# A change to a kernel

A Trainium2 kernel in Tile. Each change is traced through the code before it is run; then its result is given, and at the end why.

## The inputs

From the reference program:

~~~python
D_MODEL = 1024
BATCH = 1
SEQ = 1024
DEPTH = 2
N_META = 16
Q_BLOCK = 128
ROPE_THETA = 10000.0
EPS = 1e-6
MLA_NOPE_DIM = 128
MLA_ROPE_DIM = 64
MLA_V_DIM = 128
MLA_QK_DIM = MLA_NOPE_DIM + MLA_ROPE_DIM
MLA_HEADS = (D_MODEL // 2) // MLA_V_DIM
MLA_Q_RANK = D_MODEL // 4
MLA_KV_RANK = D_MODEL // 8
DIFF_HEAD_DIM = 64
DIFF_V_DIM = 2 * DIFF_HEAD_DIM
DIFF_HEADS = (D_MODEL // 2) // DIFF_V_DIM
MLA_OUT = MLA_HEADS * MLA_V_DIM
DIFF_OUT = DIFF_HEADS * DIFF_V_DIM
MIX_WIDTH = MLA_OUT + DIFF_OUT
IN_SIZES = (MLA_Q_RANK, MLA_KV_RANK, MLA_ROPE_DIM,
            DIFF_HEADS * 2 * DIFF_HEAD_DIM, DIFF_HEADS * 2 * DIFF_HEAD_DIM, DIFF_OUT)
IN_WIDTH = sum(IN_SIZES)
D_FF = -(-8 * D_MODEL // (3 * 256)) * 256
kernel_name = 'hymba_mla_diffattn_swiglu'
_drawn_inputs = setup_inputs
def setup_inputs(seed: int = 0) -> dict:
    key = jax.random.key(seed)
    ks = jax.random.split(key, 24)
    f32 = jnp.float32
    def w(k, shape, fan_in):
        return jax.random.normal(k, shape, f32) * (fan_in ** -0.5)
    def gain(k, shape):
        return 1.0 + 0.02 * jax.random.normal(k, shape, f32)
    return {
        'x': jax.random.normal(ks[0], (BATCH, SEQ, D_MODEL), f32),
        'meta_tokens': jax.random.normal(ks[1], (N_META, D_MODEL), f32),
        'attn_norm': gain(ks[2], (DEPTH, D_MODEL)),
        'w_in': w(ks[3], (DEPTH, D_MODEL, IN_WIDTH), D_MODEL),
        'mla_q_a_norm': gain(ks[4], (DEPTH, MLA_Q_RANK)),
        'w_q_up': w(ks[5], (DEPTH, MLA_Q_RANK, MLA_HEADS * MLA_QK_DIM), MLA_Q_RANK),
        'mla_kv_a_norm': gain(ks[6], (DEPTH, MLA_KV_RANK)),
        'w_kv_up': w(ks[7], (DEPTH, MLA_KV_RANK, MLA_HEADS * (MLA_NOPE_DIM + MLA_V_DIM)), MLA_KV_RANK),
        'mla_q_norm': gain(ks[8], (DEPTH, MLA_QK_DIM)),
        'mla_k_norm': gain(ks[9], (DEPTH, MLA_QK_DIM)),
        'diff_q_norm': gain(ks[10], (DEPTH, DIFF_HEAD_DIM)),
        'diff_k_norm': gain(ks[11], (DEPTH, DIFF_HEAD_DIM)),
        'lambda_q1': 0.1 * jax.random.normal(ks[12], (DEPTH, DIFF_HEAD_DIM), f32),
        'lambda_k1': 0.1 * jax.random.normal(ks[13], (DEPTH, DIFF_HEAD_DIM), f32),
        'lambda_q2': 0.1 * jax.random.normal(ks[14], (DEPTH, DIFF_HEAD_DIM), f32),
        'lambda_k2': 0.1 * jax.random.normal(ks[15], (DEPTH, DIFF_HEAD_DIM), f32),
        'diff_subln': gain(ks[16], (DEPTH, DIFF_V_DIM)),
        'w_o': w(ks[17], (DEPTH, MIX_WIDTH, D_MODEL), MIX_WIDTH),
        'ffn_norm': gain(ks[18], (DEPTH, D_MODEL)),
        'w_gate_up': w(ks[19], (DEPTH, D_MODEL, 2 * D_FF), D_MODEL),
        'w_down': w(ks[20], (DEPTH, D_FF, D_MODEL), D_FF),
    }
def setup_inputs(seed=0):
    import zlib
    import numpy as np
    out = dict(_drawn_inputs(seed))
    spreads = {}
    factors = {'mla_q_a_norm': 8.0,
     'mla_kv_a_norm': 8.0,
     'mla_q_norm': 8.0,
     'mla_k_norm': 8.0,
     'diff_q_norm': 3.907,
     'diff_k_norm': 4.256,
     'diff_subln': 3.709,
     'ffn_norm': 3.155}
    for name, (base, spread) in spreads.items():
        noise = np.random.default_rng([zlib.crc32(name.encode()), seed]).standard_normal(out[name].shape)
        drawn = base * np.exp(spread * noise) if base else spread * noise
        out[name] = __import__('jax').numpy.asarray(drawn.astype(out[name].dtype))
    for name, factor in factors.items():
        out[name] = (out[name] * factor).astype(out[name].dtype)
    return out
~~~

## The kernel

This version passes the check below. Parts that the changes do not touch are left out, as marked.

~~~python
import math
from contextlib import ExitStack
import concourse.bass as bass
import concourse.tile as tile
from concourse import mybir
from concourse._compat import with_exitstack
F32 = mybir.dt.float32
F32R = mybir.dt.float32r
BF16 = mybir.dt.bfloat16
I32 = mybir.dt.int32
AF = mybir.ActivationFunctionType
ALU = mybir.AluOpType
AX = mybir.AxisListType
PSUM = bass.MemoryType.PSUM
P = 128
D = 1024
NC = D // P
DEPTH = 2
SEQ = 1024
NMETA = 16
T = SEQ + NMETA
# ... lines 22 to 24 left out
HD = 64
NOPE = 128
QRANK = 256
KVRANK = 128
# ... lines 29 to 39 left out
WB = 7
CHAIN = -1000
RAWB = 3
# ... lines 43 to 55 left out
DRB = 4
# ... lines 57 to 64 left out
LATE = 3000
# ... lines 66 to 156 left out
class PoolW:
    def __init__(self, rec, cm, name, bufs):
        self.rec, self.cm, self.name, self.bufs = rec, cm, name, bufs
# ... lines 160 to 164 left out
    def tile(self, shape, dtype, tag=None, name=None, bufs=None):
        return self.rec.tile(self.pool, self.name, self.bufs, shape, dtype, tag=tag, name=name, bufs=bufs)
class Recorder:
# ... lines 168 to 173 left out
        self.ops, self.tiles, self.bias = [], {}, 0
# ... lines 175 to 178 left out
    def engine(self, eng):
        rec = self
# ... lines 181 to 184 left out
    def tile(self, pool, pname, pbufs, shape, dtype, tag=None, name=None, bufs=None):
        kw = {"name": name}
        if tag is not None:
            kw["tag"] = tag
        if bufs is not None:
            kw["bufs"] = bufs
        t = pool.tile(shape, dtype, **kw)
        key = (pname, tag or name)
        self.tiles[t.tensor.name] = {"key": key, "bufs": bufs or pbufs, "acc": [], "seq": None, "psum": bass.MemoryType.PSUM in str(t.space).upper()}
        return t
# ... lines 195 to 239 left out
    def cost(eng, name, outs, ins, kw):
# ... lines 241 to 245 left out
        if eng == "tensor":
# ... lines 247 to 251 left out
            if d.endswith("float32"):
                return max(130, 1.75 * n) + (190 if ins[0].shape[0] < 32 < n else 0), 200
            return 60, 200
        if eng == "scalar":
# ... lines 256 to 258 left out
            c += 93 * sum(1 for k in ("bias", "scale") if hasattr(kw.get(k), "ap"))
# ... lines 260 to 262 left out
        if eng == "vector":
# ... lines 264 to 268 left out
            ptr = sum(1 for a in ins[1:] if name.startswith(("tensor_scalar", "scalar_tensor")) and a.shape[-1] == 1)
            return 62 + (0.52 if fast else 1.04) * n + 68 * min(ptr, 1), 150
        if eng == "gpsimd":
# ... lines 272 to 275 left out
            if name == "tensor_scalar":
                return 150 + 0.84 * n + (93 if ins[1:] and ins[1].shape[-1] == 1 else 0), 150
# ... lines 278 to 280 left out
    def transfer(args, kw):
        o = kw["out"] if "out" in kw else args[0]
        b = 1
        for s in o.shape:
            b *= s
        return b * 4 / (360.0 if o.shape[-1] >= 128 else 180.0 if o.shape[-1] >= 64 else 90.0 if o.shape[-1] >= 32 else 9.0)
    def plan(self, bias):
# ... lines 288 to 290 left out
        for nm, t in self.tiles.items():
            if t.get("all"):
                if t["seq"] is None:
                    by_tag.setdefault(t["key"], []).append(nm)
                else:
                    held[t["key"]] = held.get(t["key"], 0) + 1
        seq = {nm: k for q in by_tag.values() for k, nm in enumerate(q)}
# ... lines 298 to 301 left out
        prio = [o.prio + bias.get(o.cls, 0) for o in ops]
# ... lines 303 to 306 left out
        free, port = dict(self.free), dict(self.port)
        dma_free, load = self.dma_free, self.load
        order, got = [], set()
        def try_alloc(i):
            for nm in ops[i].allocs:
# ... lines 312 to 319 left out
                ready[i] = max(ready[i], st["free"].pop(0))
# ... lines 321 to 333 left out
        for i, o in enumerate(ops):
# ... lines 335 to 337 left out
        while done < len(ops):
# ... lines 339 to 371 left out
            order.append((t, o, end, lat0))
# ... lines 373 to 381 left out
            for nm, n in o.names:
                u = users.get(nm)
                if u:
                    u[1] = max(u[1], end + lat0)
                    u[0] -= n
                    if u[0] == 0:
                        k = self.tiles[nm]["key"]
                        if k in state:
                            state[k]["free"].append(u[1])
                            kick(k)
        return max(free.values()), order, (free, port, dma_free, load)
    def flush(self):
        for o in self.ops:
            for p in o.preds.values():
                p.succ.append(o)
            two = {"tensor", "scalar"} <= {p.eng for p in o.preds.values()}
            o.pre = {"vector": 100 if two else 25, "scalar": 40, "gpsimd": 15, "tensor": 40 if o.name == "transpose" else 0}.get(o.eng, 0)
# ... lines 399 to 418 left out
def trunk_kernel(ctx: ExitStack, tc: tile.TileContext, x, meta_tokens, attn_norm, w_in, qa_norm, w_q_up,
                 kva_norm, w_kv_up, mq_norm, mk_norm, dq_norm, dk_norm, lq1, lk1, lq2, lk2, subln, w_o,
                 ffn_norm, w_gu, w_down, rope, out):
    nc = tc.nc
    rec = Recorder(nc, lambda a: isinstance(a, bass.AP))
    A, V, G, PE = rec.engine("scalar"), rec.engine("vector"), rec.engine("gpsimd"), rec.engine("tensor")
    dma = rec.engine("sync").dma_start
    def pool(name, bufs=1, space=None, side=None):
# ... lines 427 to 431 left out
        return PoolW(rec, tc.tile_pool(name=name, bufs=bufs, **kw), name, bufs)
# ... lines 433 to 436 left out
    G.affine_select(out=maskf, in_=maskf, pattern=[[-1, P]], compare_op=ALU.not_equal, fill=1.0,
                    base=0, channel_multiplier=1)
    identr = const.tile([P, P], F32R, name="ident")
    G.tensor_copy(identr, maskf)
    ident = r32(identr)
# ... lines 442 to 444 left out
    G.affine_select(out=maskf, in_=maskf, pattern=[[-1, P]], compare_op=ALU.is_ge, fill=NEG,
                    base=0, channel_multiplier=1)
    maskb = const.tile([P, P], BF16, name="maskb")
    G.tensor_copy(maskb, maskf)
    ones = const.tile([P, 2], F32, name="ones")
    G.memset(ones, 1.0)
    def col(name, src, n):
        t = const.tile([P, n], F32, name=name)
        dma(out=t, in_=src.rearrange("(c p) -> p c", p=P))
        return t
    def acopy(o, i, scale=None):
        if scale is None:
            A.activation(o, i, AF.Copy)
        else:
            A.activation(o, i, AF.Copy, scale=scale)
    def split(hi, lo, src, scale=None, eng=A):
        if eng is G:
            G.tensor_scalar(hi, src, scale, 1.0, ALU.mult, ALU.mult)
        else:
            acopy(hi, src, scale)
        if scale is None:
            V.tensor_sub(lo, src, r32(hi))
        else:
            V.scalar_tensor_tensor(lo, src, scale, r32(hi), ALU.mult, ALU.subtract)
    def rsqrt(pl, y, m, n, eng=None, tag="rs"):
        eng = eng or V
        t = pl.tile([P, n], F32, tag=tag + "t", name=tag + "t")[:m.shape[0]]
# ... lines 472 to 482 left out
    def rsqrt_exp(pl, y, m, n, eng, tag="rs"):
        t = pl.tile([P, n], F32, tag=tag + "t", name=tag + "t")[:m.shape[0]]
        A.activation(t, m, AF.Ln)
        A.activation(y, t, AF.Exp, scale=-0.5)
        eng.tensor_mul(t, y, y)
        eng.tensor_mul(t, t, m)
        eng.tensor_scalar(t, t, -0.5, 1.5, ALU.mult, ALU.add)
        eng.tensor_mul(y, y, t)
    def mm3(*sums):
        n = len(sums[0][1])
        for k in range(n):
            for ps, terms in sums:
                ah, al, bh, bl = terms[k]
                PE.matmul(ps, lhsT=ah, rhs=bh, start=k == 0, stop=False)
                PE.matmul(ps, lhsT=ah, rhs=bl, start=False, stop=False)
                PE.matmul(ps, lhsT=al, rhs=bh, start=False, stop=k == n - 1)
    def mm_meta(ps, mt, w, cols):
        wh, wl = w
        for c in range(NC):
            for k in ((0, 1) if c < NC - 1 else (1, 0)):
                if k == 0:
                    PE.matmul(ps[0:48, cols], lhsT=mt[:, c], rhs=wh[c][:, cols], start=c == 0, stop=c == NC - 1)
                else:
                    PE.matmul(ps[0:NMETA, cols], lhsT=mt[:, c, 0:NMETA], rhs=wl[c][:, cols], start=False, stop=False)
    def meta_sum(o, ps, cols):
        if cols.start:
            G.memset(o[:NMETA, 0:cols.start], 0.0)
# ... lines 510 to 542 stand in the diff
        ssc = lp.tile([P, NT, 3], F32, name=f"ssc{l}")
        for t in (rh, rh2, ssh, ssc):
            G.memset(t, 1.0)
# ... lines 546 to 552 stand in the diff
            V.tensor_scalar_add(nlam_all[:, l:l + 1], nlam_all[:, l:l + 1], -(0.8 - 0.6 * math.exp(-0.3 * l)))
    spill = ctx.enter_context(pool("spill", space=bass.MemoryType.DRAM))
    hsctx = ctx.enter_context(ExitStack())
    hsp = hsctx.enter_context(pool("hs0", side="left"))
    xh = hsp.tile([P, NC, T], F32R, name="hh")
    xl = hsp.tile([P, NC, T], F32R, name="hl")
    hh, hT = [xh[:, c] for c in range(NC)], [xl[:, c] for c in range(NC)]
    def first_weights(l, hd, c):
        return w_in[l, c * P:(c + 1) * P, QRANK + KVRANK + HD:QRANK + KVRANK + HD + 1536].rearrange(
            "p (i n) -> p i n", i=3)[:, :, hd * P:(hd + 1) * P]
    odp = ctx.enter_context(pool("od", bufs=4, side="right"))
    w_next, norm_next = {}, []
    def input_norm(pl, pc, tl, acc, nx):
        for t in tl:
            t0, m = tok(t)
            PE.matmul(pc[:m, t:t + 1], lhsT=acc[:, t0:t0 + m], rhs=ones[:, 0:1], start=True, stop=True)
        a_, b_ = tl[0], tl[-1] + 1
        ss, r_ = nx["ssh"], nx["rh"][:, a_:b_]
        if a_ == 0:
            V.tensor_scalar(ss[:NMETA, 0:1], pc[:NMETA, 0:1], 1.0 / D, EPS, ALU.mult, ALU.add)
        f_ = max(a_, 1)
        V.tensor_scalar(ss[:, f_:b_], pc[:, f_:b_], 1.0 / D, EPS, ALU.mult, ALU.add)
        rsqrt(pl, r_, ss[:, a_:b_], b_ - a_, tag="rn")
        V.tensor_mul(nx["rh2"][:, a_:b_], r_, r_)
    for l in range(DEPTH):
        last = l == DEPTH - 1
        g_attn, g_ffn, g_qa, g_kva, g_qk, g_sub, nlam, rh, rh2, ssh, ssc = (lps[l][k] for k in (
            "g_attn", "g_ffn", "g_qa", "g_kva", "g_qk", "g_sub", "nlam", "rh", "rh2", "ssh", "ssc"))
# ... lines 581 to 584 left out
        def rope_tables(pl, srcs, load=dma, gbias=0):
            cg = pl.tile([P, NT, 2, HD], F32, name="cg")
            sg = pl.tile([P, NT, 2, HD], F32, name="sg")
# ... lines 588 to 590 left out
            for i, src in enumerate(srcs):
                gb = pl.tile([P, 1, HD], F32, name=f"gb{i}")
                rec.bias += gbias
                dma(out=gb[:, 0, :], in_=src.partition_broadcast(P))
                rec.bias -= gbias
                V.tensor_mul(cg[:, :, i, :], cg[:, :, 1, :], gb[:, 0:1, :].to_broadcast([P, NT, HD]))
                V.tensor_mul(sg[:, :, i, :], sg[:, :, 1, :], gb[:, 0:1, :].to_broadcast([P, NT, HD]))
            return cg, sg
        def psum(cx, nm, s, x_, t, v, k_=0):
            return [cx.enter_context(pool(f"{nm}{k}{l}", bufs=n, space=PSUM)) for k, n in
                    (("psS", s), ("psX", x_), ("psT", t), ("psV", v)) + ((("psK", k_),) if k_ else ())]
        wk = {}
# ... lines 603 to 610 left out
        def scores(pi, nm, score_mms, sc, nmaps):
            c0, cn, tiles = PAIRS[pi]
            pp = wk["p"]
            probs = []
            rzs = wk["small"].tile([P, 3, 2], F32, tag="rz", name="rz", bufs=4)
            if nmaps == 2 and tiles[0] == 0:
                G.memset(rzs[:, 0], 1.0)
            for t in tiles:
                if t == 0 and last:
                    continue
                t0, rows = tok(t)
                nk = t0 + rows
# ... lines 623 to 631 left out
                zz = wk["small"].tile([P, 2, 3], F32, tag="zz", name="zz", bufs=4)
                for m in range(nmaps):
                    pm = pp.tile([P, T], F32, tag="pm", name=f"pm{nm}")
                    nb = wk["small"].tile([P, 4], F32, tag="nb", name="nb", bufs=4)
                    ex = []
                    for ti, (k0, n) in enumerate(cuts):
                        s = psS.tile([P, 512], F32, tag="s", name=f"s{nm}")
                        nn = 192 if 16 < n < 192 else n
                        mms = score_mms(m, qo, rows, k0, nn)
                        diag = k0 + n == nk
                        for i, (a_, b_) in enumerate(mms):
                            if nn == 16:
                                a_, b_ = r32(a_), r32(b_)
                            PE.matmul(s[:rows, 0:nn], lhsT=a_, rhs=b_, start=i == 0, stop=(not diag) and i == len(mms) - 1)
                        if diag:
                            PE.matmul(s[:rows, n - rows:n], lhsT=identb[:rows, :rows], rhs=maskb[:rows, :rows],
                                      start=False, stop=True)
                        V.tensor_reduce(nb[:rows, ti:ti + 1], s[:rows, 0:n], AX.X, ALU.max, negate=True)
                        ex.append((ti, k0, n, s))
                    nc_ = len(cuts)
                    if nc_ > 2:
                        V.tensor_reduce(nb[:rows, 0:1], nb[:rows, 0:nc_ - 1], AX.X, ALU.min)
                    if nc_ > 1:
                        V.scalar_tensor_tensor(nb[:rows, 3:4], nb[:rows, 0:1], nb[:rows, nc_ - 1:nc_], sc(m, t)[:rows], ALU.min, ALU.mult)
                    else:
                        V.tensor_mul(nb[:rows, 3:4], nb[:rows, 0:1], sc(m, t)[:rows])
                    for (ti, k0, n, s) in ex:
                        A.activation(pm[:rows, k0:k0 + n], s[:rows, 0:n], AF.Exp, bias=nb[:rows, 3:4],
                                     scale=sc(m, t)[:rows], accum_out=zz[:rows, m, ti:ti + 1])
                    probs.append((t, rows, qo, nk, m, pm))
                if len(cuts) > 1:
                    zs = wk["small"].tile([P, 2], F32, tag="zs", name="zs", bufs=4)
                    V.tensor_reduce(zs[:rows, 0:nmaps], zz[:rows, 0:nmaps, 0:len(cuts)], AX.X, ALU.add)
                    zs = zs[:rows, 0:nmaps]
                else:
                    zs = zz[:rows, 0:nmaps, 0]
                rz = rzs[:rows, t - tiles[0], 0:nmaps]
                V.reciprocal(rz, zs)
                if nmaps == 1:
                    pm = probs[-1][5]
                    G.tensor_scalar(pm[:rows, 0:nk], pm[:rows, 0:nk], rz, 1.0, ALU.mult, ALU.mult)
                else:
                    p0, p1 = probs[-2][5], probs[-1][5]
                    cf = wk["small"].tile([P, 1], F32, tag="cf", name="cf", bufs=2)
                    V.scalar_tensor_tensor(cf[:rows], zs[:, 0:1], nlam[:rows], rz[:, 1:2], ALU.mult, ALU.mult)
                    V.scalar_tensor_tensor(p0[:rows, 0:nk], p1[:rows, 0:nk], cf[:rows, 0:1], p0[:rows, 0:nk], ALU.mult, ALU.add)
                    probs.pop()
            return (probs, rzs) if nmaps == 2 else probs
        def values(pi, nm, probs, vt, token_major):
            c0 = PAIRS[pi][0]
            po = psV.tile([P, 512], F32, tag="v", name=f"po{nm}")
            for i, (t, rows, qo, nk, m, pm) in enumerate(probs):
                blocks = [(0, NMETA, 0)] + [(NMETA + P * b, P, b + 1) for b in range(t)]
                for g in range(0, t + 1, 4):
                    grp = blocks[g:g + 4]
                    pst = psT.tile([P, 512], F32, tag="t", name=f"pt{nm}")
                    ph = wk["pt"].tile([P, 512], F32, tag="ph", name=f"ph{nm}")
                    w = min(nk, P)
                    for gi, (k0, kn, vi) in enumerate(grp):
                        PE.transpose(pst[:w, gi * rows:gi * rows + rows], pm[:rows, k0:k0 + w], ident[:rows, :rows])
                    acopy(ph[:w, 0:len(grp) * rows], pst[:w, 0:len(grp) * rows])
                    for gi, (k0, kn, vi) in enumerate(grp):
                        p_ = ph[:w, gi * rows:gi * rows + rows]
                        if token_major:
                            PE.matmul(po[:rows, i * P:i * P + P], lhsT=p_, rhs=vt[:w, vi, :], start=vi == 0, stop=vi == t)
                        else:
                            PE.matmul(po[:, qo:qo + rows], lhsT=vt[:w, vi, :], rhs=p_, start=vi == 0, stop=vi == t)
            return po
        def compressed_norms(pl, pi, eng):
# ... lines 701 to 703 left out
            V.tensor_mul(sp, sp, rh2[:, ts_, None].to_broadcast([P, nt, 3]))
            m3 = pl.tile([P, 3, 3], F32, tag="m3", name="m3")[:, 0:nt]
            V.tensor_scalar(m3[:, :, 0:1], sp[:, :, 0:1], 1.0 / QRANK, EPS, ALU.mult, ALU.add)
            V.tensor_scalar(m3[:, :, 1:3], sp[:, :, 1:3], 1.0 / KVRANK, EPS, ALU.mult, ALU.add)
            rsqrt(pl, fp.rearrange("p a b -> p (a b)"), m3.rearrange("p a b -> p (a b)"), nt * 3, eng, tag="rc")
            eng.tensor_mul(fp, fp, rh[:, ts_, None].to_broadcast([P, nt, 3]))
            eng.tensor_mul(fc2[:, ts_], fp, fp)
        def early(k, wt, xt, raw_tile):
            for cs in (slice(0, 512), slice(512, D)):
                raw = raw_tile()
                dma(out=raw, in_=w_o[l, (HEADS + k) * P:(HEADS + k + 1) * P, cs])
                split(wt[0][:, cs], wt[1][:, cs], raw)
            split(xt[0][:, base:], xt[1][:, base:], oTd[k][:, base:])
        def early_out(wt, xt, pp, tag, cols, add):
            for c in cols:
                cs = slice(c * P, (c + 1) * P)
                for s0, n in DCH:
                    ps = pp.tile([P, 512], F32, tag=tag, name="pe")[:, 0:n]
                    mm3((ps, [(wt[0][:, cs], wt[1][:, cs], xt[0][:, s0:s0 + n], xt[1][:, s0:s0 + n])]))
                    add(c, h[:, c, s0:s0 + n], ps)
        rec.nc.scalar.preload_act_table_set("natural_log_exp_and_others")
        with ExitStack() as dctx:
            psS, psX, psT, psV, *psK = psum(dctx, "d", *DPS)
            wk["p"] = dctx.enter_context(pool(f"dp{l}", bufs=6, side="right"))
            wk["pt"] = dctx.enter_context(pool(f"dpt{l}", bufs=2, side="right"))
            wk["small"] = dctx.enter_context(pool(f"dsm{l}", bufs=3, side="right"))
# ... lines 730 to 732 left out
            xp = dctx.enter_context(pool(f"dx{l}", bufs=2, side="right"))
            wp = dctx.enter_context(pool(f"dw{l}", side="right"))
            sm = wk["small"]
            scr = hpool.tile([P, NC * T], F32R, tag="h", name="scr")
# ... lines 737 to 743 left out
            AW = QRANK + KVRANK + HD
            mt = tp.tile([P, NC, 48], F32R, name="mt")
            def meta_parts():
                for c in range(NC):
                    A.activation(mt[:, c, 0:NMETA], r32(hh[c])[:, 0:NMETA], AF.Copy)
                    V.tensor_copy(mt[:, c, NMETA:].rearrange("p (k n) -> p k n", k=2),
                                  r32(hT[c])[:, None, 0:NMETA].to_broadcast([P, 2, NMETA]))
            cdr = spill.tile([P, 2, 3, T], F32, name=f"c{l}")
            hds = spill.tile([P, NC, T], F32, name=f"hs{l}")
            def residual(c):
                for a_, b_ in ((0, 400), (400, 784), (784, T)):
                    a_ = max(a_, base)
                    hs = wp.tile([P, AW], F32, tag="raw", name="hsum", bufs=DRB)[:, 0:b_ - a_]
                    G.tensor_add(hs, r32(hh[c])[:, a_:b_], r32(hT[c])[:, a_:b_])
                    dma(out=hds[:, c, a_:b_], in_=hs)
            def x_load(t):
                t0, n = tok(t)
                sx = sm.tile([P, 3], F32, tag="sx", name="sx")
                xt = wk["p"].tile([P, T], F32, tag="pm", name="xt")
                dma(out=xt[:n, 0:D], in_=meta_tokens if t == 0 else x[0, t0 - NMETA:t0 - NMETA + n, :])
                if t in SQP:
                    q0, q1 = [wk["pt"].tile([P, 512], F32, tag="ph", name="sqx") for _ in range(2)]
# ... lines 766 to 770 left out
                for i, (a_, b_) in enumerate(() if t in SQP else ((0, 3), (3, 6), (6, 8))):
                    w = (b_ - a_) * P
                    junk = xp.tile([P, AW], F32, tag="xs", name="junk", bufs=3)
                    A.activation(junk[:n, 0:w], xt[:n, a_ * P:b_ * P], AF.Square, accum_out=sx[:n, i:i + 1])
                for a_, b_ in ((0, 4), (4, 8)):
                    pt = psS.tile([P, 512], F32, tag="s", name="px0").rearrange("p (k n) -> p k n", n=P)
                    for k in range(4):
                        PE.transpose(pt[:, k, :n], xt[:n, (a_ + k) * P:(a_ + k + 1) * P], ident[:n, :n])
# ... lines 779 to 781 left out
            def a_proj(pi):
                if pi == 0:
                    wcur["w"] = wh, wl = [], []
                    rec.bias = WBIAS
                    for c in range(NC):
                        raw = wp.tile([P, AW], F32, tag="raw", name="rawa", bufs=DRB)
                        dma(out=raw, in_=w_in[l, c * P:(c + 1) * P, 0:AW])
                        a_ = scr[:, c * AW:(c + 1) * AW]
                        b_ = scr[:, (8 + c) * AW:(9 + c) * AW]
                        split(a_, b_, raw, g_attn[:, c:c + 1])
                        wh.append(a_)
                        wl.append(b_)
                    rec.bias = 0
# ... lines 795 to 798 left out
                for t in tiles:
                    t0, n = tok(t)
                    px = psX.tile([P, 512], F32, tag="x", name="pa")
                    cx = xp.tile([P, AW], F32, tag="xs", name="cx", bufs=3)
                    if t == 0:
                        cols = slice(QRANK if last else 0, AW)
                        mm_meta(px, mt, (wh, wl), cols)
                        meta_sum(cx, px, cols)
                    else:
                        mm3((px[:n, 0:AW], [(hh[c][:, t0:t0 + n], hT[c][:, t0:t0 + n], wh[c], wl[c]) for c in range(NC)]))
                        acopy(cx[:n], px[:n, 0:AW])
                    G.tensor_copy(kr[:n, t, :], cx[:n, QRANK + KVRANK:AW])
                    sq = xp.tile([P, 256], F32, tag="sq", name="sqc")
                    for i, (a_, b_) in enumerate(((0, QRANK), (QRANK, QRANK + KVRANK), (QRANK + KVRANK, AW))):
                        A.activation(sq[:n, 0:b_ - a_], cx[:n, a_:b_], AF.Square, accum_out=ssc[:n, t, i:i + 1])
                    pt = psX.tile([P, 512], F32, tag="x", name="pct")
                    p3 = pt[:, 0:384].rearrange("p (c n) -> p c n", c=3)
                    for c in range(3):
                        PE.transpose(p3[:, c, :n], cx[:n, c * P:(c + 1) * P], ident[:n, :n])
                    cu = xp.tile([P, AW], F32R, tag="xs", name="cu", bufs=3)[:, 0:384].rearrange("p (c n) -> p c n", c=3)
                    split(cu[:, :, :n], cv[:, :, t0 - c0:t0 - c0 + n], p3[:, :, :n])
                    A.dma_start(out=cdr[:, 0, :, t0:t0 + n], in_=r32(cu[:, :, :n]))
                (G.dma_start, dma, A.dma_start)[CVQ[pi]](out=cdr[:, 1, :, c0:c0 + cn], in_=r32(cv[:, :, 0:cn]))
                if pi < FCP:
                    compressed_norms(sm, pi, G)
            def d_weights(hd):
                wcur["w"] = wh, wl = [], []
                rec.bias = WBIAS
                for c in range(NC):
                    if l > 0 and hd == 0 and c in w_next:
# ... lines 829 to 835 stand in the diff
                    a_ = scr[:, c * 384:(c + 1) * 384]
                    b_ = scr[:, (8 + c) * 384:(9 + c) * 384]
                    split(a_, b_, raw, g_attn[:, c:c + 1], G if l == 0 and hd == 0 and c in WPOOL else A)
                    wh.append(a_)
                    wl.append(b_)
                rec.bias = 0
            def d_proj(unit, _):
                hd, pi = unit
                if hd == HEADS:
                    return a_proj(pi)
                if pi == 0:
                    if hd > 0:
                        d_weights(hd)
                    for c in HC[hd]:
                        residual(c)
                    wcur["v"] = kp.tile([P, NT, P], F32, tag="vt", name="vt", bufs=2)
                    G.memset(wcur["v"][:, 0, :], 0.0)
                (wh, wl), vt, kt = wcur["w"], wcur["v"], kts[hd % 2]
                c0, cn, tiles = PAIRS[pi]
                nt = len(tiles)
                ss = sm.tile([P, 3, 4], F32, tag=f"ss{nt}", name="ss")
                rs = sm.tile([P, 3, 4], F32, tag="rs", name="rs")
                ys = []
                if nt == 3:
                    G.memset(ss, 1.0)
                pxs = {}
                for grp in ((tiles,) if pi == 3 else [(t,) for t in (tiles[-2:] + tiles[:-2] if pi == 0 and hd in TORD[l] else tiles)]):
                    sums = []
                    for t in grp:
                        t0, n = tok(t)
                        first = l > 0 and hd == 0 and pi == 1
# ... lines 867 to 870 left out
                        sums.append((pxs[t][:n, 0:384], [(hh[c][:, t0:t0 + n], hT[c][:, t0:t0 + n], wh[c], wl[c])
                                                         for c in range(NC)]))
                    if sums:
                        mm3(*sums)
                for ti, t in enumerate(tiles):
                    t0, n = tok(t)
                    px = pxs[t]
                    xs = xp.tile([P, AW], F32, tag="xs", name="xs", bufs=3)
                    if t == 0:
                        meta_sum(xs, px, slice(P if last else 0, 384))
                    else:
                        acopy(xs[:n, 0:256], px[:n, 0:256])
                    acopy(vt[:n, t, :], (xs if t == 0 else px)[:n, 256:384], rh[:n, t:t + 1])
                    sq = xp.tile([P, 256], F32, tag="sq", name="sq")
                    A.activation(sq[:n, 0:256], xs[:n, 0:256], AF.Square)
                    V.tensor_reduce(ss[:n, ti, :], sq[:n, 0:256].rearrange("p (m d) -> p m d", d=HD), AX.X, ALU.add)
                    y = xp.tile([P, 2, 2, HD], F32, tag="y", name="y", bufs=3)
                    w = xp.tile([P, 2, 2, HD], F32, tag="w", name="w")
                    x4 = xs[:n, 0:256].rearrange("p (i m d) -> p i m d", i=2, m=2)
                    V.tensor_mul(y[:n], x4, cg[:n, t, :, None, :].to_broadcast([n, 2, 2, HD]))
                    V.tensor_mul(w[:n], x4, sg[:n, t, :, None, :].to_broadcast([n, 2, 2, HD]))
                    G.tensor_add(y[:n, :, :, 0:32], y[:n, :, :, 0:32], w[:n, :, :, 32:64])
                    G.tensor_add(y[:n, :, :, 32:64], y[:n, :, :, 32:64], w[:n, :, :, 0:32])
                    ys.append(y)
                r2b = rh2[:, tiles[0]:tiles[0] + nt, None].to_broadcast([P, nt, 4])
                r1b = rh[:, tiles[0]:tiles[0] + nt, None].to_broadcast([P, nt, 4])
                V.scalar_tensor_tensor(ss[:, 0:nt], ss[:, 0:nt], 1.0 / HD, r2b, ALU.mult, ALU.mult)
# ... lines 898 to 903 left out
                for ti, t in enumerate(tiles):
                    t0, n = tok(t)
                    PE.transpose(pq[:, t0 - c0:t0 - c0 + n], ys[ti][:n, 0].rearrange("p m d -> p (m d)"), ident[:n, :n])
# ... lines 907 to 917 left out
                for ti, t in enumerate(tiles):
                    t0, n = tok(t)
                    V.tensor_mul(ys[ti][:n, 1], ys[ti][:n, 1], rs[:n, ti, 2:4, None].to_broadcast([n, 2, HD]))
                    PE.transpose(pk[:, t0 - c0:t0 - c0 + n], ys[ti][:n, 1].rearrange("p m d -> p (m d)"), ident[:n, :n])
# ... lines 922 to 926 left out
                def score_mms(m, qo, rows, k0, n, qt=qt, ql=ql, kt=kt):
                    return [(q_[:, m, qo:qo + rows], kt[:, m, k0:k0 + n]) for q_ in (qt, ql)]
# ... lines 929 to 937 left out
            def d_values(unit, st):
                hd, pi = unit
                if hd == HEADS:
# ... lines 941 to 943 left out
                f0 = probs[0][0] - tiles[0]
                tiles = [p[0] for p in probs]
                nt = len(tiles)
                po = values(pi, "d", probs, st[1], True).rearrange("p (i n) -> p i n", n=P)
                so = sm.tile([P, 3], F32, tag=f"so{nt}", name="so")
                ro = sm.tile([P, 3], F32, tag="ro", name="ro")
                ot = xp.tile([P, 3, P], F32, tag="ot", name="ot", bufs=1)
                if nt == 3:
                    G.memset(so, 1.0)
                for i, t in enumerate(tiles):
                    n = tok(t)[1]
                    sqo = xp.tile([P, P], F32, tag="sqo", name="sqo", bufs=2)
                    A.activation(sqo[:n], po[:n, i], AF.Square, scale=rz[:n, f0 + i, 0:1], accum_out=so[:n, i:i + 1])
                V.tensor_scalar(so[:, 0:nt], so[:, 0:nt], 1.0 / P, EPS, ALU.mult, ALU.add)
                rsqrt_exp(sm, ro[:, 0:nt], so[:, 0:nt], nt, G, tag="ro")
                G.tensor_mul(ro[:, 0:nt], ro[:, 0:nt], rz[:, f0:f0 + nt, 0])
                if nt == 3:
                    V.tensor_scalar_mul(ot[:NMETA, 0], po[:NMETA, 0], ro[:NMETA, 0:1])
                f_ = nt - 2
                V.tensor_mul(ot[:, f_:nt], po[:, f_:nt], ro[:, f_:nt, None].to_broadcast([P, 2, P]))
                pt = psV.tile([P, 512], F32, tag="v", name="pot")
                q0 = tok(tiles[0])[0]
                for i, t in enumerate(tiles):
                    t0, n = tok(t)
# ... lines 968 to 973 stand in the diff
                        x_load(t)
                    s_ = slice(tl[0], tl[-1] + 1)
                    V.tensor_scalar(ssh[:, s_], ssh[:, s_], 1.0 / D, EPS, ALU.mult, ALU.add)
                    rsqrt(sm, rh[:, s_], ssh[:, s_], len(tl))
                    V.tensor_mul(rh2[:, s_], rh[:, s_], rh[:, s_])
# ... lines 979 to 984 stand in the diff
                d_weights(0)
                norm_next.pop()(sm, psV.tile([P, 512], F32, tag="v", name="pc"))
            rec.bias = TLB if l == 0 else 0
            cg, sg = rope_tables(tp, (dq_norm[l], dk_norm[l]))
            rec.bias = 0
            pipeline([(hd, pi) for hd in range(HEADS + 1) for pi in range(4)], (d_proj, d_scores, d_values), DAH, DOR)
            rec.bias = EBIAS[0]
            h = hpool.tile([P, NC, T], F32, tag="h", name="h")
            eraw = wk["p"].tile([P, T], F32, tag="pm", name="eraw")
            raws = [eraw[:, 0:512], eraw[:, 512:D]]
            ewt, ext = [[wk["p"].tile([P, T], F32R, tag="pm", name=nm) for _ in range(2)] for nm in ("ewt", "ext")]
            early(0, ewt, ext, lambda: raws.pop(0))
            def add(c, o, ps):
                if c in E0V:
                    V.tensor_copy(o, ps)
                else:
                    acopy(o, ps)
            early_out(ewt, ext, psS, "s", range(NC - 1, -1, -1), add)
            rec.bias = 0
            rec.flush()
        hsctx.close()
        with ExitStack() as mctx:
            psS, psX, psT, psV, *psK = psum(mctx, "m", *MPS)
            omp = octx.enter_context(pool(f"om{l}", bufs=4, side="right"))
            oTm = [omp.tile([P, T], F32, tag="o", name=f"oTm{k}") for k in range(HEADS)]
            oT = oTm + oTd
            xp = mctx.enter_context(pool(f"mx{l}", bufs=2, side="right"))
            wp = mctx.enter_context(pool(f"mw{l}", bufs=2, side="right"))
            tp = mctx.enter_context(pool(f"mtab{l}", side="right"))
            wk["small"] = mctx.enter_context(pool(f"msm{l}", bufs=3, side="right"))
            wk["p"] = mctx.enter_context(pool(f"mp{l}", bufs=4, side="right"))
            qp = mctx.enter_context(pool(f"mq{l}", bufs=2, side="right"))
            wk["pt"] = mctx.enter_context(pool(f"mpt{l}", bufs=2, side="right"))
# ... lines 1018 to 1021 left out
            for c0, c1 in ((0, 272), (272, 528), (528, T)):
                dma(out=r32(chl)[:, :, :, c0:c1], in_=cdr[:, :, :, c0:c1])
                if c0 == 0:
                    cg, sg = rope_tables(tp, (mq_norm[l, NOPE:NOPE + HD], mk_norm[l, NOPE:NOPE + HD]), dma, GBB)
            for pi in range(FCP, 4):
                rec.bias = FCB
                compressed_norms(wk["small"], pi, V)
                rec.bias = 0
            sm = wk["small"]
            QW = NOPE + HD
            def m_weights(hd):
                rq = wp.tile([P, 2, QW], F32, tag="rq", name="rq", bufs=1)
                dma(out=rq, in_=w_q_up[l, :, hd * QW:(hd + 1) * QW].rearrange("(c p) n -> p c n", p=P))
                rkv = wp.tile([P, 2 * P], F32, tag="rkv", name="rkv", bufs=1)
                dma(out=rkv, in_=w_kv_up[l, :, hd * 256:(hd + 1) * 256])
                qh = wp.tile([P, 2, QW], F32R, tag="qh", name="qh")
                ql = wp.tile([P, 2, QW], F32R, tag="ql", name="ql")
                for c in range(2):
                    split(qh[:, c], ql[:, c], rq[:, c], g_qa[:, c:c + 1])
                kvh = wp.tile([P, 256], F32R, tag="kvh", name="kvh")
                kvl = wp.tile([P, 256], F32R, tag="kvl", name="kvl")
                split(kvh, kvl, rkv, g_kva[:, 0:1])
                wcur["w"] = qh, ql, kvh, kvl
            def m_proj(unit, _):
                hd, pi = unit
                if hd in RH:
                    k = 4 * RH.index(hd) + pi
                    for c in range(k * NC // (4 * len(RH)), (k + 1) * NC // (4 * len(RH))):
                        residual_add(c)
                if pi == 0:
                    if hd > 0:
                        m_weights(hd)
# ... lines 1054 to 1065 left out
                for ti, t in enumerate(tiles):
# ... lines 1067 to 1072 left out
                    xs = xp.tile([P, 512], F32, tag="xs", name="mxs", bufs=6)
                    if t == 0 and last:
                        G.memset(xs[:n, 0:QW], 0.0)
                    else:
                        acopy(xs[:n, 0:QW], px[:n, 0:QW])
                    acopy(xs[:n, 256:512], px[:n, 256:512])
                    V.tensor_scalar_mul(vt[:n, t, :], xs[:n, 384:512], fkv)
                    sq = xp.tile([P, QW], F32, tag="sq", name="msq")
                    A.activation(sq[:n], xs[:n, 0:QW], AF.Square, accum_out=ss[:n, ti, 0:1])
                    A.activation(sq[:n, 0:NOPE], xs[:n, 256:384], AF.Square, accum_out=ss[:n, ti, 1:2])
                    y = xp.tile([P, 256], F32, tag="y", name="my", bufs=4)
                    w = xp.tile([P, HD], F32, tag="w", name="mw")
                    xr = xs[:n, NOPE:QW]
# ... lines 1086 to 1089 left out
                    ys.append((y, xs))
                if hd == 0:
                    rec.bias = KRB
                    k_rope(pi)
                    rec.bias = 0
# ... lines 1095 to 1107 left out
                for ti, t in enumerate(tiles):
                    t0, n = tok(t)
                    PE.transpose(pq[:, t0 - c0:t0 - c0 + n], ys[ti][1][:n, 0:128], ident[:n, :n])
                split(qt[:, 0, 0:cn], qt[:, 1, 0:cn], pq[:, 0:cn], g_qk[:, 0:1])
                pk = (psK[0] if psK else psT).tile([P, 512], F32, tag="k" if psK else "t", name="mpk")
                for ti, t in enumerate(tiles):
# ... lines 1114 to 1116 left out
                    PE.transpose(pk[:, t0 - c0:t0 - c0 + n], ys[ti][0][:n, 128:256], ident[:n, :n])
                split(kt[:, 0, c0:c0 + cn], kt[:, 1, c0:c0 + cn], pk[:, 0:cn])
                pr_ = (psK[0] if psK else psT).tile([P, 512], F32, tag="k" if psK else "t", name="mpr")
                for ti, t in enumerate(tiles):
                    t0, n = tok(t)
                    PE.transpose(pr_[:, t0 - c0:t0 - c0 + n], ys[ti][0][:n, 0:128], ident[:n, :n])
# ... lines 1123 to 1129 left out
                def score_mms(m, qo, rows, k0, n, qt=qt, kt=kt):
                    q_ = [qt[:, i, qo:qo + rows] for i in range(4)]
# ... lines 1132 to 1137 left out
            def early_add(m):
                def add(c, o, ps):
                    if c % 4 < m:
                        et = cp_.tile([P, 512], F32, tag="et", name="et", bufs=ETB)[:, 0:ps.shape[-1]]
# ... lines 1142 to 1148 left out
            early(1, *e1, lambda: cp_.tile([P, 512], F32, tag="et", name="raw", bufs=ETB))
            def residual_add(c):
                for s0, n in DCH:
                    et = cp_.tile([P, 512], F32, tag="et", name="hr", bufs=ETB)[:, 0:n]
                    dma(out=et, in_=hds[:, c, s0:s0 + n])
                    G.tensor_add(h[:, c, s0:s0 + n], h[:, c, s0:s0 + n], et)
            def k_rope(pi):
                tl = PAIRS[pi][2]
                ts_, nt = slice(tl[0], tl[-1] + 1), len(tl)
                w = xp.tile([P, 2, 3, HD], F32, tag="wr", name="wr", bufs=1)[:, :, 0:nt]
# ... lines 1159 to 1163 left out
            def m_scores(unit, st):
                if unit == (0, 0):
                    rec.bias = EBIAS[1]
                    early_out(*e1, psS, "s", range(NC), early_add(2))
                    rec.bias = 0
# ... lines 1169 to 1174 left out
            pipeline([(hd, pi) for hd in range(HEADS) for pi in range(4)], (m_proj, m_scores, m_values), MAH, MOR)
            ews = cp_.tile([P, 6, T], F32R, tag="ch", name="ews")
            ewt, ext = [ews[:, 0], ews[:, 1]], [ews[:, 2], ews[:, 3]]
            rec.bias = EBIAS[2]
            early(2, ewt, ext, lambda: cp_.tile([P, 512], F32, tag="et", name="raw", bufs=ETB))
            rec.bias = EBIAS[3]
            early_out(ewt, ext, psX, "x", range(NC), early_add(1))
            rec.bias = 0
            rec.flush()
# ... lines 1184 to 1191 left out
        hsp = hsctx.enter_context(pool(f"hs{l + 1}", bufs=NC, side="left"))
        adr = spill.tile([P, NJ // 2 - 2, 7, HN], F32, name=f"a{l}")
        adp = spill.tile([P, 4, T], F32, name=f"ap{l}")
        hdr = spill.tile([P, NC, T], F32, name=f"h{l}")
        with ExitStack() as fctx:
            wp = fctx.enter_context(pool(f"fw{l}", bufs=WB, side="right"))
# ... lines 1198 to 1205 left out
            def halves(nm):
                t = {k: hsp.tile([P, T], F32R, tag=nm, name=f"{nm}{k}") for k in sorted(range(NC), key=lambda k: k - 4 in EARLY)}
                return [t[k] for k in range(NC)]
            def raw_tile(src, nm, nb=4):
                raw = wp.tile([P, T], F32, tag="raw", name=nm, bufs=RAWB)[:, 0:256 * nb].rearrange("p (c n) -> p c n", c=nb)
                dma(out=raw, in_=src.rearrange("(c p) n -> p c n", p=P))
                return raw
            def operand(src):
                nb = src.shape[1]
                hi = wp.tile([P, 4, P], F32R, tag="wh", name="wh")[:, 0:nb]
                lo = wp.tile([P, 4, P], F32R, tag="wl", name="wl")[:, 0:nb]
                split(hi, lo, src)
                return hi, lo
            def product(ps, n, w, b, s0, first, stop=True, more=False):
                kw = dict(skip_group_check=True) if more else {}
                wh, wl = w
                for c in range(len(b)):
                    bh, bl = (x[:, s0:s0 + n] for x in b[c])
                    PE.matmul(ps, lhsT=wh[:, c], rhs=bh, start=first and c == 0, stop=False, **kw)
                    PE.matmul(ps, lhsT=wh[:, c], rhs=bl, start=False, stop=False, **kw)
                    PE.matmul(ps, lhsT=wl[:, c], rhs=bh, start=False, stop=stop and c == len(b) - 1, **kw)
# ... lines 1227 to 1230 left out
            def squares(acc, src, n, first):
                if first:
                    A.activation(acc, src, AF.Square)
                else:
                    sq = tp.tile([P, UW], F32, tag="s1", name="sqf")
                    A.activation(sq[:, 0:n], src, AF.Square)
# ... lines 1237 to 1239 left out
            hn = [None] * NC
            B11, B12, B21, B22 = [], [], [], []
            T1, T2, T3, T4 = [], [], [], []
            def norm_chunk(ck):
                acc, (s0, n) = accs[ck], CHK[ck]
                rec.bias = CHAIN
                pc = nbank("pc")
                cs = slice(ck * NS, ck * NS + NS)
                for i, (a_, m) in enumerate(SEG):
                    PE.matmul(pc[:m, i:i + 1], lhsT=acc[:, a_:a_ + m], rhs=ones[:, 0:1], start=True, stop=True)
# ... lines 1250 to 1271 left out
            def combos(ck):
# ... lines 1273 to 1280 left out
                xs = [(r32(hn[c]), r32(hn[c + 4])) for c in range(4)]
# ... lines 1282 to 1455 left out
            places = [(omp, "o")] * 2 + [(hsp, "nh"), (hsp, "nl")] * NC + [(odp, "o")] * 4 + [(omp, "o")] * 2
            count = [0]
            def place(nm):
                pl, tag = places[count[0] % len(places)]
                count[0] += 1
                return pl.tile([P, T], F32R, tag=tag, name=nm)
# ... lines 1462 to 1477 left out
                        rb = wp.tile([P, T], F32, tag="raw", name="rb", bufs=RAWB)[:, 0:1024].rearrange("p (j n) -> p j n", j=2)
                        dma(out=rb, in_=w_down[l, r0 + 4 * P:r0 + 6 * P, 256 * p:256 * p + 512].rearrange("(j p) n -> p j n", p=P))
                    rd = wp.tile([P, T], F32, tag="raw", name="rd2", bufs=RAWB)[:, 0:1024].rearrange("p (q j n) -> p q j n", q=2, j=2)
# ... lines 1481 to 1559 left out
            for j0 in (0, NJ - 2):
# ... lines 1561 to 1567 left out
                    ra = wp.tile([P, T], F32, tag="raw", name="ra", bufs=RAWB)
# ... lines 1569 to 1575 left out
                        rd = wp.tile([P, T], F32, tag="raw", name="rd", bufs=RAWB)[:, 0:D].rearrange("p (j n) -> p j n", j=2)
# ... lines 1577 to 1585 left out
                if final and not last:
                    for c in range(WN):
                        w2 = odp.tile([P, T], F32R, tag="o", name="wnext")
                        raw = wp.tile([P, T], F32, tag="raw", name="rawn", bufs=RAWB)[:, 0:384]
# ... lines 1590 to 1645 left out
def kernel(**inputs):
# ... lines 1647 to 1654 left out
    for name, arr in feeds:
        a = _np.ascontiguousarray(arr)
        arrays[f"in_{name}_dram"] = a
        args.append(nc.dram_tensor(f"in_{name}_dram", a.shape, _mybir.dt.from_np(a.dtype), kind="ExternalInput").ap())
    for i, (shape, dtype) in enumerate(_OUTS):
        dt = _mybir.dt.from_np(_np.dtype(dtype))
        args.append(nc.dram_tensor(f"out_{i}_dram", shape, dt, kind="ExternalOutput").ap())
# ... lines 1662 to 1667 left out
~~~

## The check

Each version is built for the chip and then run in the instruction-level simulator with its race detector on. The run must end, and the outputs must be finite and agree with the reference within bounds. A version can fail by a data race, a semaphore race, a deadlock, NaN or inf, wrong values, a read of memory that it has not written, or a refusal by the build. The simulator fills memory that was never written with NaN and refuses most reads of bytes that still belong to an earlier tile. Tile gives a tile its slot at its first write; tiles of one tag take their slots in the order in which the code first writes them, while other ready work may be reordered; a deadlock over slots is found when the kernel is built. The race detector takes semaphore waits and drains, with what follows from them, as order. Queue order serves between TensorE's matmuls and transposes, except in the row-tile case below; on another engine it does not order a compute instruction's write after an earlier compute instruction's read, whatever the distance. It also counts as data races, when nothing orders them, two engines on one PSUM bank and 32-partition quadrant, reads included; two matmuls from different row tiles of one tiling mode into one bank and quadrant; and two Pool instructions in which different Q7 cores both read or both write the same 16 partitions, the cores being counted from each operand's start partition. A wait on an engine's compute instruction covers its earlier compute instructions. Most reads of SBUF or PSUM bytes last written under another tensor's name are refused, padding included.

## Change 1, to the kernel above

~~~diff
--- before.py
+++ after.py
@@ -510,33 +510,49 @@
         acopy(o[:NMETA, cols], ps[0:NMETA, cols])
         V.tensor_add(o[:NMETA, cols], o[:NMETA, cols], ps[32:32 + NMETA, cols])
     lp = ctx.enter_context(pool("layers", side="left"))
-    def gain(name, src, n, late=True):
-        t = lp.tile([P, DEPTH, n], F32, name=name)
-        rec.bias = LATE if late else 0
-        dma(out=t, in_=src.rearrange("l (c p) -> p l c", p=P))
+    GAINS = (("g_ffn", ffn_norm), ("g_qa", qa_norm), ("g_kva", kva_norm), ("g_sub", subln), ("g_k", mk_norm[:, 0:NOPE]),
+             ("g_qk", mq_norm[:, 0:NOPE]))
+    gs, places, row = {"g_attn": lp.tile([P, DEPTH, NC], F32, name="g_attn")}, [], 0
+    gall = lp.tile([P, DEPTH * (NC + 6) + 4 * DEPTH], F32, name="gains")
+    for name, src in GAINS:
+        n = DEPTH * src.shape[1] // P
+        gs[name] = gall[:, row:row + n].rearrange("p (l n) -> p l n", l=DEPTH)
+        places.append((row, n, src.rearrange("l (c p) -> (l c) p", p=P)))
+        row += n
+    lamv = gall[:HD, row:row + 4 * DEPTH].rearrange("p (k l) -> p l k", k=4)
+    g_k = gs.pop("g_k")
+    lams = lp.tile([P, DEPTH, 2], F32, name="lams")
+    lam4 = lp.tile([HD, DEPTH, 2], F32, name="lam4")
+    nlam_all = lp.tile([P, DEPTH], F32, name="nlam")
+    def first_gains(pl, pp):
+        rows = pl.tile([P, 448], F32, tag="xs", name="grow", bufs=3)[:DEPTH * NC, 0:P]
+        dma(out=rows, in_=attn_norm.rearrange("l (c p) -> (l c) p", p=P))
+        pg = pp.tile([P, 512], F32, tag="v", name="pga")[:, 0:DEPTH * NC]
+        PE.transpose(pg, rows, ident[:DEPTH * NC, :DEPTH * NC])
+        V.tensor_copy(gs["g_attn"].rearrange("p l c -> p (l c)"), pg)
+    def other_gains(pl, pp):
+        rec.bias = LATE
+        n_ = row + 4 * DEPTH
+        rows = pl.tile([P, 448], F32, tag="xs", name="grow2", bufs=3)[:n_, 0:P]
+        G.memset(rows, 0.0)
+        for r, n, src in places:
+            A.dma_start(out=rows[r:r + n], in_=src)
+        for k, src in enumerate((lq1, lk1, lq2, lk2)):
+            A.dma_start(out=rows[row + k * DEPTH:row + (k + 1) * DEPTH, 0:HD], in_=src)
+        pg = pp.tile([P, 512], F32, tag="v", name="pgo")[:, 0:n_]
+        PE.transpose(pg, rows, ident[:n_, :n_])
+        V.tensor_copy(gall, pg)
+        V.tensor_mul(gs["g_qk"], gs["g_qk"], g_k)
+        for l in range(DEPTH):
+            V.tensor_scalar_mul(gs["g_sub"][:, l], gs["g_sub"][:, l], 0.2 + 0.6 * math.exp(-0.3 * l))
+        V.tensor_mul(lam4, lamv[:, :, 0::2], lamv[:, :, 1::2])
         rec.bias = 0
-        return t
-    gs = dict(g_attn=gain("g_attn", attn_norm, NC, False), g_ffn=gain("g_ffn", ffn_norm, NC), g_qa=gain("g_qa", qa_norm, 2),
-              g_kva=gain("g_kva", kva_norm, 1), g_sub=gain("g_sub", subln, 1))
-    g_k = gain("g_k", mk_norm[:, 0:NOPE], 1)
-    gs["g_qk"] = gain("g_qk", mq_norm[:, 0:NOPE], 1)
-    V.tensor_mul(gs["g_qk"], gs["g_qk"], g_k)
-    lams = lp.tile([P, DEPTH, 2], F32, name="lams")
-    lam4 = lp.tile([HD, DEPTH, 4], F32, name="lam4")
-    nlam_all = lp.tile([P, DEPTH], F32, name="nlam")
-    rec.bias = LATE
-    for k, src in enumerate((lq1, lk1, lq2, lk2)):
-        dma(out=lam4[:, :, k], in_=src.rearrange("l d -> d l"))
-    rec.bias = 0
-    V.tensor_mul(lam4[:, :, 0:2], lam4[:, :, 0::2], lam4[:, :, 1::2])
     kr = lp.tile([P, NT, HD], F32, name="kr")
     G.memset(kr, 0.0)
     fc = lp.tile([P, NT, 3], F32, name="fc")
     fc2 = lp.tile([P, NT, 3], F32, name="fc2")
     lps = []
     for l in range(DEPTH):
-        lam_init = 0.8 - 0.6 * math.exp(-0.3 * l)
-        V.tensor_scalar_mul(gs["g_sub"][:, l], gs["g_sub"][:, l], 1.0 - lam_init)
         rh = lp.tile([P, NT], F32, name=f"rh{l}")
         rh2 = lp.tile([P, NT], F32, name=f"rh2{l}")
         ssh = lp.tile([P, NT], F32, name=f"ssh{l}")
@@ -546,7 +562,7 @@
         lps.append(dict({k: v[:, l] for k, v in gs.items()}, nlam=nlam_all[:, l:l + 1], rh=rh, rh2=rh2, ssh=ssh, ssc=ssc))
     def lambdas(pp):
         pl = pp.tile([P, 512], F32, tag="v", name="pl")
-        PE.matmul(pl[:, 0:2 * DEPTH], lhsT=ones[:HD, 0:1].to_broadcast([HD, P]), rhs=lam4[:, :, 0:2], start=True, stop=True)
+        PE.matmul(pl[:, 0:2 * DEPTH], lhsT=ones[:HD, 0:1].to_broadcast([HD, P]), rhs=lam4, start=True, stop=True)
         A.activation(lams.rearrange("p a b -> p (a b)"), pl[:, 0:2 * DEPTH], AF.Exp)
         V.tensor_sub(nlam_all, lams[:, :, 1], lams[:, :, 0])
         for l in range(DEPTH):
@@ -829,7 +845,12 @@
                         wh.append(w_next[c][0])
                         wl.append(w_next[c][1])
                         continue
-                    raw = wp.tile([P, AW], F32, tag="raw", name="raw", bufs=DRB)[:, 0:384]
+                    if l == 0 and hd == 0 and c >= DRB:
+                        if c % 2 == 0:
+                            two = wk["p"].tile([P, T], F32, tag="pm", name="raw2")
+                        raw = two[:, 384 * (c % 2):384 * (c % 2) + 384]
+                    else:
+                        raw = wp.tile([P, AW], F32, tag="raw", name="raw", bufs=DRB)[:, 0:384]
                     rec.bias = RLB[c] if l == 0 and hd == 0 else WBIAS
                     dma(out=raw.rearrange("p (i n) -> p i n", i=3), in_=first_weights(l, hd, c))
                     rec.bias = WBIAS
@@ -968,6 +989,7 @@
                     PE.transpose(pt[:, t0 - q0:t0 - q0 + n], ot[:n, i], ident[:n, :n])
                 acopy(oTd[hd][:, q0:c0 + cn], pt[:, 0:c0 + cn - q0], g_sub)
             if l == 0:
+                first_gains(xp, psV)
                 for pi in range(4):
                     tl = PAIRS[pi][2]
                     for t in tl:
@@ -979,6 +1001,7 @@
                     if pi == 0:
                         meta_parts()
                         d_weights(0)
+                other_gains(xp, psV)
                 lambdas(psV)
             else:
                 meta_parts()
~~~

### Trace

1. The diff, hunk by hunk.
   - Gains hunk: the separate gain tiles become one tile `gall` [128, DEPTH*(NC+6)+4*DEPTH], and `g_attn` keeps its own tile. `lam4` shrinks to [64,2,2]. New functions `first_gains` and `other_gains` use pool tag "xs" (3 slots) and PSUM tag "v". The `g_sub` scaling, the `g_qk` product and the lambda products move into `other_gains`.
   - Lambda hunk: the matmul's `rhs` is now the whole of `lam4`.
   - `d_weights` hunk: for layer 0, head 0, `c >= DRB`, `raw` comes from halves of a "pm" tile.
   - Call hunks: `first_gains(xp, psV)` before the x loop, `other_gains(xp, psV)` before `lambdas`.

2. Column counts in `gall`. `n = DEPTH * src.shape[1] // P` gives ffn 2*1024/128 = 16, qa 4, kva 2, subln 2, mk 2, mq 2. Starts are 0, 16, 20, 22, 24, 26, and `row` ends at 28. The width is 2*(8+6)+8 = 36 = 28+8, so the lambda columns 28..35 fit exactly.

3. Does each column carry the right value? Source rows are `(l c)`, so the ffn row is 8*l+c. The view `p (l n) -> p l n` with l=2 reads column 8*l+n. For qa, row 2*l+c matches column 2*l+n. After the transpose, partition p holds element c*128+p, which is what the removed `p l c` load gave. `lps` takes `v[:, l]`, so `g_ffn` is [128,8] and `g_sub` is [128,1], as before. `g_k` is popped before `lps` is built and is not among the unpacked keys.

4. Is every byte of `rows` written before the transpose? In `other_gains`, `G.memset(rows, 0.0)` covers partitions 0..35, columns 0..127. Six DMAs then fill rows 0..27. Four more fill rows 28+2k..29+2k, columns 0..63. Columns 64..127 of rows 28..35 stay zero. In `first_gains`, one DMA fills all 16x128 elements. The memset and the DMAs overlap, and Tile tracks write-after-write, so they are ordered.

5. The transposes. `PE.transpose(pg, rows, ident[:n_, :n_])` takes in [36,128], identity [36,36], out [128,36]. The 16-row one is the same form. Both start at partition 0, and `pg` spans 144 or 64 bytes of one 2 KiB bank, in fp32. The evacuations `V.tensor_copy(gall, pg)` and the copy into `g_attn` have one PSUM input each, and their shapes match ([128,36] and [128,16]). Neither the memset nor the DMAs touch PSUM, so the PSUM page's bar on Pool and DMA is kept. DMA destinations at partitions such as 22 or 30 involve no compute engine.

6. Is the source view of the sliced norms legal? `mk_norm[:, 0:NOPE]` has row step 192, and `l (c p) -> (l c) p` gives c a count of 1. The result should be step 192, count 2, since a dim of size 1 adds no address. Strictly, a merge routine that compared 192 with 128 without regard to size 1 could refuse it. The routine is not printed and the Trainium skill does not say. This stays as a residual doubt, not a fault the lines show.

7. Lambdas. `lamv` is `p (k l) -> p l k` over columns 28+2k+l, and the DMA puts source k, layer l at row 28+2k+l. Slices `0::2` and `1::2` pick (lq1, lq2) and (lk1, lk2). The product is [64,2,2]. The matmul contracts 64 partitions, with `rhs` [64,2,2] against `pl[:, 0:4]`, and the column order 2*l+k is what `lams` [128,2,2] expects. The `g_sub` factor is 0.2+0.6*exp(-0.3*l), equal to 1-lam_init.

8. Do the closures see the right names? `places` is later rebound in the feed-forward part to pool pairs. `other_gains` runs only under `l == 0`, in the attention part that precedes that rebinding, and it runs at trace time. `row` has no printed rebinding after the GAINS loop; most of the left-out lines cannot be checked for it.

9. First reads against first writes. `g_attn` is first read in `d_weights(0)`, after `first_gains` at the head of the branch. `g_sub` is read in `d_values`, inside the pipeline that follows `other_gains`. `g_qa`, `g_kva`, `g_qk` are read in the MLA part, and `g_ffn`'s read is unprinted but belongs to the later feed-forward part. The printed reads all follow their writer in record order, so the dependencies exist whatever the bias. Lines 730 to 732, 737 to 743 and 779 to 781 are left out.

10. The raw buffers. With DRB = 4, c = 0..3 take "raw" slots. c = 4 creates `two` and uses columns 0..383, c = 5 uses 384..767, c = 6 creates another, and c = 7 uses 384..767 of that. The last byte column 767 is below T = 1040. At c = 5 and 7 `two` is bound, because `c % 2 == 0` ran one trip earlier; the `continue` needs `l > 0`. Each half is written by its own DMA under its own tile name before `split` reads exactly those 384 columns. A Pool split reads SBUF only.

11. Could slots deadlock? "pm" has 6 slots. The code order is xt for t=0.. of the first pair, two `raw2`, then more xt. A `raw2` is freed by splits that need only its DMA, `g_attn` and `scr`; none waits for a later xt. In "xs", grow is freed by the first transpose. grow2 is freed by the second, which needs tag "v" after pga, and pga is freed by its Vector copy. `LATE` makes grow2 late, so later "xs" tiles queue behind it, yet its memset depends on no later tile. It becomes the eligible work once others block. The first write of `two` might come from c = 5's DMA if RLB differs, but both halves belong to one tile and its turn in the tag is unchanged. RLB and the allocation lines are left out.

12. Space. grow is [128,448], the existing AW for that tag, and "pm" and "v" shapes are the existing ones. The left pool loses small tiles and gains 144 bytes, so growth is nil.

13. Neighbours on the engines. The new Scalar DMAs write a fresh tile, with waits made by Tile. The in-place `V.tensor_mul(gs["g_qk"], gs["g_qk"], g_k)` follows the copy of `gall` with Tile's own dependency. No two Pool instructions are added whose ranges cross cores, since the memset starts at partition 0. No manual wait was removed.

14. Weighing. No certain fault was found. The riskiest new access is the transpose of `rows` with its part-filled lambda rows, closed by `G.memset(rows, 0.0)`. What remains is the size-1 merge of step 6 and the unseen planner. The forecast is that the version will pass.

Verdict before the run: it passes the check (chance of passing: 85 in 100).

### Result

The version passed the check.

## Why change 1 passed

A near version read memory that it had not written, or went out of bounds:

~~~text
RuntimeError: Attempt to read data for sbuf tensor gains_72 (id: 12) accessed memory that's uninitialized
~~~

From that version to this one:

~~~diff
--- before.py
+++ after.py
@@ -544,4 +544,6 @@
         V.tensor_copy(gall, pg)
         V.tensor_mul(gs["g_qk"], gs["g_qk"], g_k)
+        for l in range(DEPTH):
+            V.tensor_scalar_mul(gs["g_sub"][:, l], gs["g_sub"][:, l], 0.2 + 0.6 * math.exp(-0.3 * l))
         V.tensor_mul(lam4, lamv[:, :, 0::2], lamv[:, :, 1::2])
         rec.bias = 0
@@ -552,6 +554,4 @@
     lps = []
     for l in range(DEPTH):
-        lam_init = 0.8 - 0.6 * math.exp(-0.3 * l)
-        V.tensor_scalar_mul(gs["g_sub"][:, l], gs["g_sub"][:, l], 1.0 - lam_init)
         rh = lp.tile([P, NT], F32, name=f"rh{l}")
         rh2 = lp.tile([P, NT], F32, name=f"rh2{l}")
~~~

`gall` is first filled by one line, `V.tensor_copy(gall, pg)`, inside `other_gains`; the in-place `g_qk` product and `g_sub` scaling write parts of it again, and both read it first. That function is called only in the `l == 0` branch, long after the setup code. Every use of a view of `gall` must therefore be written after that line, because Tile orders a read only behind writes already recorded.

The easiest use to miss is the in-place scaling of `gs["g_sub"][:, l]`, which reads what it writes. Before the change each gain tile was loaded by its own `dma` before the setup loop `for l in range(DEPTH)`, so scaling there was safe. Here it stands after the copy in `other_gains`, with the factor `0.2 + 0.6 * math.exp(-0.3 * l)`, equal to `1.0 - lam_init`.

The near version kept the scaling in the setup loop, while `gall` was still unwritten. The simulator refused a read of `gains_72`, the tile named `gains`. The message does not name the instruction, but the differing lines only move the scaling to after the copy, and with that move the version passes, so the scaling was the reader. The deciding rule, that memory never written must as a rule not be read, comes from the check and the message.

The `g_qk` product and the `lam4` product also follow the copy, and the printed consumers of the views of `gall` come later still.

On a chip. No chip run of this version is shown, and a pass in the simulator leaves that open.

The trace in hindsight. The forecast was right. Step 9 decided it by placing the readers after their writers, together with step 7, which checked the scaling factor. Step 9 lists the consumers, though, and does not test the scaling itself as the first reader of the `g_sub` columns; step 1 only records that it moved. One detail of step 10 is false: the two halves do not each have their own tile name, since both are slices of the one tile `two`, named `raw2`, as step 11 says. Its conclusion stands, because each DMA writes exactly the 384 columns that its `split` reads. The pass settles that the builder accepts the size-1 merge doubted in step 6, and that the slot order of "xs", "pm" and "v" in step 11 does not deadlock, although RLB and the allocation lines are left out. Steps 8, 9 and 11 rested in part on left-out lines.

To carry over. When several separately loaded tiles are merged into one that a deferred function fills, list every reader of its views, in-place updates in setup loops included, and check that each is written after the filling line.
